# A change to a kernel

A Trainium2 kernel in raw Bass. Each change is traced through the code before it is run; then its result is given, and at the end why.

## The inputs

From the reference program:

~~~python
D_MODEL = 1024
BATCH = 1
SEQ = 256
DEPTH = 2
CHUNK = 64
Q_BLOCK = 128
NORM_EPS = 1e-6
MAX_STREAM_OFFSET = 4096
GDN_HEADS = 8
GDN_DK = 128
GDN_DV = 128
CONV_WIDTH = 4
GDN_QKV = 2 * GDN_HEADS * GDN_DK + GDN_HEADS * GDN_DV
GDN_Z = GDN_HEADS * GDN_DV
MLA_HEADS = 8
MLA_Q_LORA = 384
MLA_KV_LORA = 256
MLA_NOPE = 128
MLA_ROPE = 64
MLA_V = 128
MLA_QK_DIM = MLA_NOPE + MLA_ROPE
ROPE_BASE = 10000.0
D_FF = 4 * D_MODEL
N_BRANCHES = 2
PROJ_SIZES = (GDN_QKV, GDN_Z, GDN_HEADS, GDN_HEADS, MLA_Q_LORA, MLA_KV_LORA, MLA_ROPE, N_BRANCHES * D_MODEL)
PROJ_WIDTH = GDN_QKV + GDN_Z + 2 * GDN_HEADS + MLA_Q_LORA + MLA_KV_LORA + MLA_ROPE + N_BRANCHES * D_MODEL
kernel_name = "hybrid_gdn_mla_sandwich_trunk"
~~~

The reference program's inputs, by name, type and shape:

~~~text
x: float32 [1, 256, 1024]
positions: int32 [1, 256]
w_in: float32 [2, 1024, 6864]
conv_w: float32 [2, 4, 3072]
A_log: float32 [2, 8]
dt_bias: float32 [2, 8]
gdn_norm_w: float32 [2, 128]
q_a_norm_w: float32 [2, 384]
w_uq: float32 [2, 384, 1536]
kv_a_norm_w: float32 [2, 256]
w_ukv: float32 [2, 256, 2048]
w_branch_a: float32 [2, 1024, 1024]
w_branch_b: float32 [2, 1024, 1024]
w_out: float32 [2, 1024, 1024]
pre_mix_norm_w: float32 [2, 1024]
post_mix_norm_w: float32 [2, 1024]
pre_ffn_norm_w: float32 [2, 1024]
post_ffn_norm_w: float32 [2, 1024]
w_ff1: float32 [2, 1024, 4096]
w_ff2: float32 [2, 4096, 1024]
~~~

## The kernel

This version passes the check below. Parts that the changes do not touch are left out, as marked.

~~~python
from contextlib import ExitStack
import math
import numpy as np
import concourse.bass as bass
from concourse import mybir
F32 = mybir.dt.float32
F32R = mybir.dt.float32r
I32 = mybir.dt.int32
ALU = mybir.AluOpType
ACT = mybir.ActivationFunctionType
AX = mybir.AxisListType.X
P = 128
DEPTH, D, S = 2, 1024, 256
KD = D // P
NT = S // P
H, DK = 8, 128
ROPE, QL, KVL = 64, 384, 256
KQ, KKV = QL // P, KVL // P
EPS = 1e-6
CHUNK = 64
QKV = 3 * H * DK
# ... lines 22 to 25 left out
RING = 4
SIZES = [2 ** i for i in range(1, 7)]
PRE_MIX, POST_MIX, PRE_FFN, POST_FFN, CONV = 0, KD, 2 * KD, 3 * KD, 4 * KD
QA = CONV + 4 * (QKV // P)
KVA = QA + KQ
GDN = KVA + KKV
ALOG = GDN + 1
DTB = ALOG + H
NPRM = DTB + H
C_ID, C_UT, C_NEG, C_M1, C_LV, C_ONE, C_PERM, C_AM, C_FREQ = 0, 128, 256, 384, 512, 896, 1024, 1152, 1408
# ... lines 36 to 43 stand in the diff
            n += pieces
    return jobs, int(n)
JOBS, NPIECE = jobs_of_a_layer()
# ... lines 47 to 53 stand in the diff
def steps_through(n, job=False):
    if job:
        return sum(len(p) for _, _, p in JOBS[:n + 1])
# ... lines 57 to 59 left out
NSTEP = steps_through(NJOB - 1, job=True)
def evacs_through(j):
# ... lines 62 to 68 stand in the diff
        flush()
        if after:
            late.append((after, i))
    def flush():
        o.extend(late)
        late.clear()
    for i in range(4):
# ... lines 76 to 78 left out
        o.append(("conv", i))
        if i == 1:
# ... lines 81 to 123 stand in the diff
        if n < 4:
            job("z", n)
# ... lines 126 to 142 left out
    for i in range(4):
        job("yb", i, "hsplit")
# ... lines 145 to 161 stand in the diff
    with ExitStack() as ctx:
        base = [((nc.sbuf_base + 31) // 32) * 32]
# ... lines 164 to 173 left out
        xT = keep("xT", [P, KD, S])
# ... lines 175 to 177 left out
        cst = keep("cst", [P, NCST])
        prm_all = keep("prm_all", [P, DEPTH, NPRM])
        prm = keep("prm", [P, NPRM])
        cosT = keep("cosT", [P, S])
        sinT = keep("sinT", [P, S])
        sq = [keep(f"sq{i}", [P, 512]) for i in range(2)]
        rn = [keep(f"rn{i}", [P, 512]) for i in range(2)]
        ab_all = keep("ab_all", [P, DEPTH, KD * 16])
        ab_hi = keep("ab_hi", [P, KD * 16], F32R)
        ab_lo = keep("ab_lo", [P, KD * 16], F32R)
        sm = keep("sm", [P, 14, 32])
# ... lines 189 to 198 left out
        uh = ph("uh", [P, KD, S], 0, F32R)
# ... lines 200 to 205 left out
        DT = ph("DT", [P, 4, 4, P], 52)
        LT = ph("LT", [P, 4, 4, P], 60)
# ... lines 208 to 212 left out
        krx = ph("krx", [P, S], 81)
        kra = ph("kra", [P, S], 82)
        rl = ph("rl", [P, S], 83)
        latT = ph("latT", [P, 5, S], 84)
# ... lines 217 to 220 left out
        kn = ph("kn", [P, H, S], 111)
        kr = ph("kr", [P, S], 119)
        krz = ph("krz", [P, 2, S], 84)
        vt = ph("vt", [P, NT, H, DK], 120)
        utmp = ph("utmp", [P, KD, S], 99)
        usq = ph("usq", [P, KD, S], 107)
        abT = ph("abT", [16, S], 116)
        X = ph("X", [P, 4, 4, P], 52)
        PB = ph("PB", [P, 4, 4, 64], 32)
        qd = ph("qd", [P, H, P], 36)
# ... lines 231 to 247 left out
        fuh = ph("fuh", [P, KD, S], 0, F32R)
        ful = ph("ful", [P, KD, S], 8, F32R)
        yT = ph("yT", [P, KD, S], 120)
        futmp = ph("futmp", [P, KD, S], 16)
        fusq = ph("fusq", [P, KD, S], 24)
# ... lines 253 to 255 left out
        pos_i = ph("pos_i", [P, S], 0, I32)
        ang = ph("ang", [P, 4, S], 8)
        dense = [psum(f"dense{i}") for i in range(3)]
        side = [psum(f"side{i}") for i in range(5)]
# ... lines 260 to 263 left out
        ones = cst[:, C_ONE:C_ONE + P]
        perm = cst[:, C_PERM:C_PERM + P]
        amask = cst[:, C_AM:C_AM + S]
        def over_heads(ap, n):
            return ap.rearrange("p (a w) -> p a w", a=1).broadcast_to([P, n, ap.shape[1]])
        def along(ap, w):
            return ap.rearrange("p (n a) -> p n a", a=1).broadcast_to([P, ap.shape[1], w])
# ... lines 271 to 277 stand in the diff
        rises_per_layer = {}
        def signal(name, rises):
# ... lines 280 to 286 stand in the diff
        ab_split_lo, ab_mm, ab_z, ab_abs = (signal("ab_split_lo", 1), signal("ab_mm", 1), signal("ab_z", 2), signal("ab_abs", 1))
        ab_ex, ab_w, ab_ln, ab_rc = (signal("ab_ex", 1), signal("ab_w", 2), signal("ab_ln", 1), signal("ab_rc", 1))
        ab_sp, ab_a, ab_g, gc_mm = (signal("ab_sp", 3), signal("ab_a", 2), signal("ab_g", 1), signal("gc_mm", 1))
        gc_copied, gc_exp, conv_mid, silu_done = (signal("gc_copied", 3), signal("gc_exp", 2), signal("conv_mid", 72), signal("silu_done", 12))
# ... lines 291 to 297 stand in the diff
        x1_mask, x1_xt, x1_mm, x1_out = (signal("x1_mask", 4), signal("x1_xt", 4), signal("x1_mm", 4), signal("x1_out", 4))
        lv_p, lv_p_out, lv_v = (signal("lv_p", 24), signal("lv_p_out", 24), signal("lv_v", 24))
# ... lines 300 to 304 left out
        on_hi, on_lo, qr_mm, qr_b = (signal("on_hi", 4), signal("on_lo", 4), signal("qr_mm", 2), signal("qr_b", 4))
        qr_out, sc_mm, sm_mask, sm_max = (signal("qr_out", 2), signal("sc_mm", 6), signal("sm_mask", 6), signal("sm_max", 6))
# ... lines 307 to 313 stand in the diff
        def due(l, s, n):
            return l * rises_per_layer[s.name] + n
# ... lines 316 to 323 left out
        def piece_width(n):
            kind = next(k for k, _, p in JOBS if n in p)
            return KQ * 256 if kind == "uq" else PIECE
        def splits_wanted(j):
# ... lines 328 to 342 stand in the diff
                for s in range(RING):
                    sp.wait_ge(lo_ready, i * RING + s + 1)
                    sp.dma_start(raw[s][:], w_in[i * RING + s]).then_inc(loaded[s], 16)
            sp.wait_ge(x_by_pool, due(DEPTH, x_by_pool, 2))
            sp.wait_ge(x_by_dve, due(DEPTH, x_by_dve, 2))
            sp.dma_start(out, xT[:]).then_inc(s_out, 16)
            sp.wait_ge(s_out, 16)
        @block.tensor
        def _(pe):
            mm = nc.tensor.matmul
# ... lines 353 to 378 left out
            def job(l, j):
# ... lines 380 to 390 left out
                elif kind in ("ya", "yb", "out"):
                    a_, b_ = {"ya": (oh, ol), "yb": (ah, al), "out": (hh, hl)}[kind]
# ... lines 393 to 403 left out
                elif kind == "uq":
                    n = pieces[0]
                    piece(l, n)
                    if i == 0:
                        pe.wait_ge(lat_lo, due(l, lat_lo, 2))
                    r = chunk_products(bank, n, KKV, KQ, 256, lath, latl, True, True, KQ)
                    r.then_inc(steps_done, 1)
# ... lines 411 to 416 stand in the diff
                            o_ = bank[:, c * S:(c + 1) * S]
                            mm(o_, whi[n % RING][:, ws], lath[:, k, :], start=(k == 0), stop=False)
# ... lines 419 to 421 left out
                elif kind == "vt":
# ... lines 423 to 425 left out
                    for k in range(KKV):
                        a_, b_ = lath[:, k, t * P:(t + 1) * P], latl[:, k, t * P:(t + 1) * P]
# ... lines 428 to 440 left out
                elif kind == "ff2":
                    for h_, n in enumerate(pieces):
                        piece(l, n)
                        if i == 0:
# ... lines 445 to 451 stand in the diff
                        pe.wait_ge(squared, due(l, squared, 4 * w + c // 2 + 1))
                    r = mm(side[0][:, 0:S], ones, q_[:, c, :], start=(c == 0), stop=(c == KD - 1))
                r.then_inc(sumsq, 1)
            def ab(l, _):
                pe.wait_ge(ab_split_lo, due(l, ab_split_lo, 1))
# ... lines 457 to 464 left out
            def logits(l, _):
# ... lines 466 to 498 left out
            def nrm(l, i):
# ... lines 500 to 505 left out
                mm(side[1 + 2 * (i % 2)][:], ones, sq[i % 2][:], start=True, stop=True).then_inc(nrm_mm, 1)
            def latn(l, i):
                if i == 0:
                    pe.wait_ge(vtrans_out, due(l, vtrans_out, 4))
                    pe.wait_ge(lat_sq, due(l, lat_sq, 1))
# ... lines 511 to 519 stand in the diff
                        r = mm(side[4][:, 0:S], ones, sq_q[:, e * S:(e + 1) * S], start=(e == 0), stop=(e == 2))
                    r.then_inc(lat_mm, 1)
            def ktrans(l, half):
                pe.wait_ge(nrm_out, due(l, nrm_out, 6 + 2 * half))
                if half == 0:
                    pe.wait_ge(dec_eg, due(l, dec_eg, 1))
# ... lines 526 to 528 left out
            def decay(l, g):
                b_ = 2 * (g % 2)
                if g == 0:
                    pe.wait_ge(nrm_out, due(l, nrm_out, 8))
                    pe.wait_ge(dec_eg, due(l, dec_eg, 2))
                elif g == 1:
                    pe.wait_ge(ktrans_out, due(l, ktrans_out, 2))
                else:
                    pe.wait_ge(dec_out, due(l, dec_out, 2 * (g - 1)))
                for e, h in enumerate(heads_of(g)):
                    cols = slice(e * P, (e + 1) * P)
                    ts_ = slice(g // 2 * P, (g // 2 + 1) * P)
                    mm(side[b_][:, cols], kT[:, h, ts_], kT[:, h, ts_], start=True, stop=True)
                    r = mm(side[b_ + 1][:, cols], kT[:, h, ts_], qT[:, h, ts_], start=True, stop=True)
                r.then_inc(dec_mm, 1)
# ... lines 544 to 638 left out
            def tr(l, n):
# ... lines 640 to 645 left out
            def pv(l, n):
# ... lines 647 to 650 left out
                for e, h in enumerate(hs):
                    o_ = side[3 + n % 2][:, e * P:(e + 1) * P]
                    for kt in range(qt + 1):
# ... lines 654 to 667 stand in the diff
                for what, n in ORDER:
                    if what in do:
                        do[what](l, n)
        @block.scalar
        def _(act):
            A = nc.scalar.activation
            def copy(o_, i_):
                return A(o_, i_, ACT.Copy)
            def split_hi(l, n):
                s = n % RING
                w = piece_width(n)
                act.wait_ge(loaded[s], (l * (NPIECE // RING) + n // RING + 1) * 16)
                act.wait_ge(steps_done, l * NSTEP + steps_through(n - RING) + RING)
                copy(whi[s][:, 0:w], raw[s][:, 0:w]).then_inc(hi_ready, 1)
            def rsqrt(l, rises, n, out_, in_, scale, bias_exp):
# ... lines 683 to 705 stand in the diff
                act.wait_ge(ab_abs, due(l, ab_abs, 1))
                A(sm[:, 2, :], sm[:, 1, :], ACT.Exp, scale=-1.0).then_inc(ab_ex, 1)
                act.wait_ge(ab_w, due(l, ab_w, 1))
                A(sm[:, 4, :], sm[:, 3, :], ACT.Ln).then_inc(ab_ln, 1)
                act.wait_ge(ab_sp, due(l, ab_sp, 3))
                A(sm[:, 8, :].rearrange("p (t n) -> p t n", t=NT)[:, :, 8:16],
                  sm[:, 7, :].rearrange("p (t n) -> p t n", t=NT)[:, :, 8:16], ACT.Exp, scale=-1.0).then_inc(ab_a, 1)
# ... lines 713 to 719 stand in the diff
                if kind in ("v", "q", "k"):
                    n = j
                    dst, chunk0 = conv_place(n)
                    for c in range(2):
                        x_ = A(dst[:, 2 * (n % 4) + c, :], bank[:, c * S:(c + 1) * S], ACT.Identity,
                               scale=prm[:, CONV + 3 * (QKV // P) + chunk0 + c:CONV + 3 * (QKV // P) + chunk0 + c + 1])
                    x_.then_inc(tap0, 1)
                    if n >= 2:
                        act.wait_ge(conv_mid, due(l, conv_mid, 6 * (n - 1)))
                    copy(cb[n % 2][:], bank[:]).then_inc(act_evac, 1)
# ... lines 730 to 740 stand in the diff
                elif kind == "kn":
                    copy(kn[:, pair, :], bank[:]).then_inc(act_evac, 1)
                elif kind == "vt":
                    h0 = 4 * (i // 2)
                    copy(vt[:, i % 2, h0:h0 + 4, :], bank[:]).then_inc(act_evac, 1)
                elif kind == "z":
                    if i == 0:
# ... lines 748 to 757 stand in the diff
                A(dst, dst, ACT.Silu).then_inc(silu_done, 1)
            def vtrans(l, i):
                t, half = i // 2, i % 2
                act.wait_ge(vtrans_mm, due(l, vtrans_mm, i + 1))
                copy(vtok[:, t, 4 * half:4 * half + 4, :], side[3 + i % 2][:]).then_inc(vtrans_out, 1)
            def lnexp(l, i):
                nc.scalar.preload_act_table_set("natural_log_exp_and_others")
                if i == 0:
# ... lines 766 to 792 stand in the diff
                copy(X[:, g], side[g][:]).then_inc(x1_out, 1)
            def lvT(l, i):
                act.wait_ge(lv_t, due(l, lv_t, i + 1))
                copy(XT[:, i % 4], side[i % 4][:]).then_inc(lv_t_out, 1)
            def t_st(l, half):
                act.wait_ge(t_stm, due(l, t_stm, half + 1))
                copy(st[:, 4 * half:4 * half + 4, :], side[2 + half][:]).then_inc(t_sto, 1)
            def t_o(l, half):
# ... lines 801 to 804 left out
            def onrm(l, i):
# ... lines 806 to 809 left out
            def osplit(l, i):
# ... lines 811 to 815 left out
            def tr(l, n):
# ... lines 817 to 820 left out
            def pv(l, n):
# ... lines 822 to 825 left out
            def sig(l, _):
                nc.scalar.preload_act_table(ACT.Sigmoid)
                act.wait_ge(dve_evac, l * NDVE_EVAC + evacs_through(FIRST["gate"] + 7)[1])
                flat = gates[:].rearrange("p b c s -> p (b c s)")
                for i in range(4):
                    part = flat[:, i * 1024:(i + 1) * 1024]
                    A(part, part, ACT.Sigmoid).then_inc(sig_done, 1)
                nc.scalar.preload_act_table_set("natural_log_exp_and_others")
            def hsplit(l, i):
# ... lines 835 to 853 stand in the diff
                    for p_ in pieces:
                        split_hi(l, p_)
# ... lines 856 to 858 left out
        def _(dve):
            V = nc.vector
            TT, TS, STT = V.tensor_tensor, V.tensor_scalar, V.scalar_tensor_tensor
            dve.sem_inc(lo_ready, RING)
            dve.sem_inc(x_by_dve, 2)
            def f32(ap):
                return ap.bitcast(F32)
            def split_lo(l, n):
                s = n % RING
                w = piece_width(n)
                dve.wait_ge(hi_ready, l * NPIECE + n + 1)
                TT(wlo[s][:, 0:w], raw[s][:, 0:w], f32(whi[s][:, 0:w]), ALU.subtract).then_inc(lo_ready, 1)
# ... lines 871 to 900 stand in the diff
            def logits(l, _):
                by_t = lambda n: sm[:, n, :].rearrange("p (t n) -> p t n", t=NT)
# ... lines 903 to 905 left out
                TT(by_t(0)[:, :, 0:8], raw_[:, :, 0:8], over_t(prm[:, DTB:DTB + H]), ALU.add).then_inc(ab_z, 1)
                TS(by_t(0)[:, :, 8:16], raw_[:, :, 8:16], -1.0, None, ALU.mult).then_inc(ab_z, 1)
# ... lines 908 to 930 left out
            def conv(l, n):
# ... lines 932 to 934 left out
                for back in range(1, 4):
                    for c in range(2):
                        m = 2 * (back - 1) + c
                        y_, x_ = dst[:, 2 * (n % 4) + c, back:], cb[n % 2][:, c, 0:S - back]
                        if back > 1:
                            dve.wait_ge(conv_mid, due(l, conv_mid, 6 * n + m - 1))
                        STT(y_, x_, col(CONV + (3 - back) * (QKV // P) + chunk0 + c), y_, ALU.mult,
                            ALU.add).then_inc(conv_mid, 1)
            def dt(l, g):
                dve.wait_ge(dt_mm, due(l, dt_mm, g + 1))
                dve.wait_ge(dt_fut, due(l, dt_fut, g + 1))
                TT(DT[:, g], heads4(side[g % 3][:]), DT[:, g], ALU.add).then_inc(dt_arg, 1)
            def nrm(l, i):
# ... lines 948 to 962 stand in the diff
                    dve.wait_ge(kr_mm, due(l, kr_mm, 1))
                    TT(kr[:], side[4][:, S:2 * S], sinT[:], ALU.mult).then_inc(kr_b, 1)
                    TT(kra[:], krx[:], cosT[:], ALU.mult).then_inc(kr_b, 1)
                    dve.wait_ge(kr_b, due(l, kr_b, 2))
                    TT(kr[:], kr[:], kra[:], ALU.add).then_inc(kr_b, 1)
                    dve.wait_ge(kr_b, due(l, kr_b, 3))
                    for e in range(2):
                        TS(krz[:, e, :], kr[:], cst[:, C_FREQ + 2 + e:C_FREQ + 3 + e], None, ALU.mult).then_inc(kr_out, 1)
            def qrope(l, i):
                q_ = qr[:, 2 * i:2 * i + 2, :]
# ... lines 973 to 988 left out
            def decay(l, g):
                b_ = 2 * (g % 2)
                dve.wait_ge(dec_mm, due(l, dec_mm, g + 1))
                dve.wait_ge(dec_exp, due(l, dec_exp, g + 1))
                for e, h in enumerate(heads_of(g)):
                    beta = sm[:, 8, 16 * (g // 2) + 8 + h:16 * (g // 2) + 9 + h]
                    x_ = STT(LT[:, g, e, :], side[b_][:, e * P:(e + 1) * P], beta, DT[:, g, e, :], ALU.mult, ALU.mult)
                x_.then_inc(dec_out, 1)
                TT(AT[:, g], heads4(side[b_ + 1][:]), DT[:, g], ALU.mult).then_inc(dec_out, 1)
# ... lines 998 to 1050 left out
            def pv(l, n):
# ... lines 1052 to 1057 left out
            def job(l, j):
                kind, i, _ = JOBS[j]
                bank = dense[j % 3]
                if kind in EVAC_BY_ACT:
                    return
                dve.wait_ge(steps_done, products_done(l, j))
                pair = slice(2 * (i % 4), 2 * (i % 4) + 2)
                b2 = bank[:].rearrange("p (c s) -> p c s", c=2)
                if kind == "gate":
                    V.tensor_copy(gates[:, i // 4, pair, :], b2).then_inc(dve_evac, 1)
# ... lines 1068 to 1073 stand in the diff
                    for c in range(2):
                        x_ = TS(yT[:, 2 * i + c, :], bank[:, c * S:(c + 1) * S], col((POST_FFN if w else POST_MIX) + 2 * i + c),
                                None, ALU.mult)
                    x_.then_inc(dve_evac, 1)
                elif kind == "yb":
                    TT(hB[i % 2][:].rearrange("p (c s) -> p c s", c=2), b2, gates[:, 1, pair, :],
                       ALU.mult).then_inc(dve_evac, 1)
                    dve.wait_ge(dve_evac, l * NDVE_EVAC + evacs_through(j)[1])
                    TT(hA[:, pair, :], hA[:, pair, :], hB[i % 2][:].rearrange("p (c s) -> p c s", c=2),
                       ALU.add).then_inc(h_sum, 1)
                elif kind == "ff1":
                    TS(fr[i % 4][:], bank[:], 0.0, None, ALU.max).then_inc(dve_evac, 1)
# ... lines 1086 to 1089 left out
            def post(l, w):
                dve.wait_ge(y_r, due(l, y_r, 2 * w + 2))
                dve.wait_ge(dve_evac, l * NDVE_EVAC + evacs_through(FIRST["ff2" if w else "out"] + 3)[1])
                def times_norm(c):
                    pair = slice(2 * c, 2 * c + 2)
                    TT(yT[:, pair, :], yT[:, pair, :], over_heads(rn[0][:, 0:S], 2), ALU.mult).then_inc(y_scaled, 1)
                for c in (0, 2):
# ... lines 1097 to 1099 left out
                    pair = slice(2 * c + 2, 2 * c + 4)
                    TT(xT[:, pair, :], xT[:, pair, :], yT[:, pair, :], ALU.add).then_inc(x_by_dve, 1)
            def fsplit(l, i):
# ... lines 1103 to 1114 stand in the diff
                ins.then_inc(s_trig, 1)
                dve.wait_ge(s_trig, n_[0])
# ... lines 1117 to 1124 left out
            for dst, shift, add in ((0, 0.25, 0.5 * math.pi), (1, 0.0, 0.0)):
# ... lines 1126 to 1130 left out
                step(STT(A_(dst), A_(3), -t3, A_(dst), ALU.mult, ALU.add))
                step(TS(A_(dst), A_(dst), add, None, ALU.add))
# ... lines 1133 to 1138 stand in the diff
                        split_lo(l, p_)
                    if what in do:
                        do[what](l, n)
        @block.gpsimd
        def _(pool):
            G = nc.gpsimd.tensor_tensor
            def nrm(l, i):
# ... lines 1146 to 1149 left out
                G(sq[i % 2][:], src, src, ALU.mult).then_inc(nrm_sq, 1)
            def dt(l, g):
# ... lines 1152 to 1164 stand in the diff
                pool.wait_ge(x1_mask, due(l, x1_mask, g + 1))
                G(XT[:, g], over_heads(ident, 4), XT[:, g], ALU.subtract).then_inc(x1_xt, 1)
            def onrm(l, i):
# ... lines 1168 to 1172 left out
            def osplit(l, i):
# ... lines 1174 to 1176 left out
                G(o_, o_, zs[:, 2 * i:2 * i + 2, :].rearrange("p c s -> p (c s)"), ALU.mult).then_inc(on_z, 1)
            def fsplit(l, i):
                pool.wait_ge(dve_evac, l * NDVE_EVAC + evacs_through(FIRST["ff1"] + i)[1])
                G(fr[i % 4][:], fr[i % 4][:], fr[i % 4][:], ALU.mult).then_inc(f_sq, 1)
            def post(l, w):
                for c in (0, 2):
# ... lines 1183 to 1190 stand in the diff
                    if what in do:
                        do[what](l, n)
# ... lines 1193 to 1199 left out
    for lv, s in enumerate(SIZES):
# ... lines 1201 to 1211 left out
def blocks(w, k0, kn_, cols):
    a = w[k0 * P:(k0 + kn_) * P][:, cols]
    return a.reshape(kn_, P, -1).transpose(1, 0, 2).reshape(P, -1)
def lay_out_weights(w_in, w_uq, w_ukv, w_a, w_b, w_out, w_ff1, w_ff2):
# ... lines 1216 to 1221 left out
    pieces = []
    for lyr in range(DEPTH):
        def wide(w, cols, kd=KD):
            for h_ in range(kd // 4):
                pieces.append(blocks(w, 4 * h_, 4, cols))
        for start in (v0, q0, k0):
            for i in range(4):
                wide(w_in[lyr], start + 256 * i + r(256))
        krope = kr0 + r(ROPE)
# ... lines 1231 to 1236 stand in the diff
                cols = np.concatenate([(2 * i + e) * per_head + r(DK) for e in range(2)])
            else:
# ... lines 1239 to 1248 stand in the diff
        for w in (w_a, w_b, w_out):
            for i in range(4):
# ... lines 1251 to 1256 left out
def lay_out_params(p):
    out = []
    for lyr in range(DEPTH):
        cols = [p[n][lyr].reshape(-1, P).T for n in ("pre_mix_norm_w", "post_mix_norm_w", "pre_ffn_norm_w", "post_ffn_norm_w")]
# ... lines 1261 to 1263 left out
        out.append(np.concatenate(cols, axis=1))
    return np.ascontiguousarray(np.stack(out, axis=1))
# ... lines 1266 to 1286 left out
~~~

## The check

Each version is built for the chip and then run in the instruction-level simulator with its race detector on. The run must end, and the outputs must be finite and agree with the reference within bounds. A version can fail by a data race, a semaphore race, a deadlock, NaN or inf, wrong values, a read of memory that it has not written, or a refusal by the build. The simulator fills memory that was never written with NaN and refuses most reads of bytes that still belong to an earlier tile.

## Change 1, to the kernel above

~~~diff
--- before.py
+++ after.py
@@ -36,8 +36,8 @@
 NCST = C_FREQ + 4
 def jobs_of_a_layer():
     jobs, n = [], 0
-    for kind, count, pieces in (("v", 4, 2), ("q", 4, 2), ("k", 4, 2), ("lat", 3, 2), ("uq", 6, 1), ("kn", 4, 0.5),
-                                ("vt", 4, 0.5), ("z", 4, 2), ("gate", 8, 2), ("ya", 4, 2), ("yb", 4, 2),
+    for kind, count, pieces in (("v", 4, 2), ("q", 4, 2), ("k", 4, 2), ("lat", 3, 2), ("kn", 4, 0.5), ("vt", 4, 0.5),
+                                ("uq", 6, 1), ("z", 4, 2), ("gate", 8, 2), ("ya", 4, 2), ("yb", 4, 2),
                                 ("out", 4, 2), ("ff1", 16, 2), ("ff2", 4, 8)):
         for i in range(count):
             jobs.append((kind, i, list(range(int(n), max(int(n) + 1, int(n + pieces))))))
@@ -47,7 +47,7 @@
 FIRST = {}
 for _j, (_k, _i, _p) in enumerate(JOBS):
     FIRST.setdefault(_k, _j)
-EVAC_BY_ACT = {"v", "q", "k", "lat", "uq", "kn", "vt", "z"}
+EVAC_BY_ACT = {"v", "q", "k", "uq", "kn", "vt", "z"}
 NJOB = len(JOBS)
 NACT_EVAC = sum(k in EVAC_BY_ACT for k, _, _ in JOBS)
 NDVE_EVAC = NJOB - NACT_EVAC
@@ -62,7 +62,7 @@
     mine = JOBS[j][0] in EVAC_BY_ACT
     return mine, sum((k in EVAC_BY_ACT) == mine for k, _, _ in JOBS[:j + 1])
 def schedule():
-    o = [("start", 0), ("pre", 0)]
+    o = [("start", 0), ("sq", 0), ("sq", 1), ("sq", 2), ("sq", 3), ("norm", 0)]
     late = []
     def job(kind, i, after=None):
         o.append(("job", FIRST[kind] + i))
@@ -81,43 +81,49 @@
             o += [("logits", 0), ("silu", 0)]
         if i:
             late.append(("silu", i))
-        if i == 2:
+        if i == 3:
             o.append(("gc", 0))
     for i in range(4):
         job("q", i)
         o.append(("conv", 4 + i))
         late.append(("silu", 4 + i))
-        o += [("vtrans", i), ("dt", i)]
+        if i:
+            o += [("vtrans", i - 1), ("dt", i - 1)]
     for i in range(4):
         job("k", i)
         o.append(("conv", 8 + i))
         late.append(("silu", 8 + i))
-    flush()
-    o.append(("lnexp", 0))
-    for i in range(8):
-        o.append(("nrm", i))
-        flush()
-        if i in (1, 3, 5):
-            job("lat", i // 2)
-            late.append(("latn", i // 2))
-    fill = [("uq", i) for i in range(6)] + [("kn", i) for i in range(4)] + [("vt", i) for i in range(4)]
-    o += [("ktrans", 0), ("ktrans", 1)]
+        if i == 0:
+            o += [("vtrans", 3), ("dt", 3)]
+    job("lat", 0)
+    o += [("lnexp", 0), ("nrm", 0), ("nrm", 1)]
+    job("lat", 1)
+    o += [("nrm", 2), ("latn", 0), ("nrm", 3)]
+    job("lat", 2)
+    o += [("nrm", 4), ("nrm", 5)]
+    job("kn", 0)
+    o += [("nrm", 6), ("nrm", 7)]
+    job("kn", 1)
+    o += [("latn", 1), ("ktrans", 0)]
+    job("kn", 2)
+    o.append(("ktrans", 1))
+    job("kn", 3)
     for g in range(4):
         o.append(("decay", g))
-        job(*fill.pop(0)) if g < 2 else None
+        job("vt", g)
     for g in range(4):
         o.append(("x1", g))
+        if g == 1:
+            job("uq", 0)
     for lv in range(len(SIZES)):
         for step in ("lvP", "lvV", "lvT"):
             for g in range(4):
                 o.append((step, lv * 4 + g))
-            if fill and step != "lvT":
-                kind, i = fill.pop(0)
-                job(kind, i)
-                if kind == "uq" and i >= 4:
-                    late.append(("qrope", i - 4))
+            if step == "lvP" and lv < 5:
+                job("uq", 1 + lv)
+                if lv >= 3:
+                    late.append(("qrope", lv - 3))
     flush()
-    assert not fill
     steps = ("t_v0", "t_st", "t_ks", "t_v1", "t_o")
     for n, step in enumerate(steps):
         o += [(step, 0), (step, 1)]
@@ -145,17 +151,17 @@
     flush()
     for i in range(4):
         job("out", i)
-        late.append(("ysum", i))
-    flush()
-    o += [("post", 0), ("pre", 1)]
+        if i in (1, 2):
+            o.append(("yadd", i - 1))
+    o += [("ysum", 0), ("post", 0), ("sq", 4), ("sq", 5), ("sq", 6), ("sq", 7), ("norm", 1)]
     for i in range(16):
         job("ff1", i, "fsplit")
     flush()
     for i in range(4):
         job("ff2", i)
-        late.append(("ysum", 4 + i))
-    flush()
-    o.append(("post", 1))
+        if i in (1, 2):
+            o.append(("yadd", 1 + i))
+    o += [("ysum", 1), ("post", 1)]
     return o
 ORDER = schedule()
 def build(nc, x_in, pos_in, w_in, ab_in, prm_in, cst_in, out):
@@ -271,7 +277,7 @@
         def S_(name):
             return ctx.enter_context(nc.semaphore(name))
         loaded = [S_(f"loaded{i}") for i in range(RING)]
-        s_in, s_out = S_("s_in"), S_("s_out")
+        s_tab, s_in, s_out = S_("s_tab"), S_("s_in"), S_("s_out")
         s_trig, s_trig_a = S_("s_trig"), S_("s_trig_a")
         hi_ready, lo_ready, steps_done = S_("hi_ready"), S_("lo_ready"), S_("steps_done")
         act_evac, dve_evac = S_("act_evac"), S_("dve_evac")
@@ -280,7 +286,7 @@
             s = S_(name)
             rises_per_layer[s.name] = rises
             return s
-        weighted, x_by_pool, x_by_dve = (signal("weighted", 2), signal("x_by_pool", 4), signal("x_by_dve", 4))
+        x_by_pool, x_by_dve, y_add = (signal("x_by_pool", 4), signal("x_by_dve", 4), signal("y_add", 4))
         prm_ready, squared, sumsq, rnorm = (signal("prm_ready", 1), signal("squared", 8), signal("sumsq", 2), signal("rnorm", 4))
         pre_scaled, u_hi, u_lo, ab_split_hi = (signal("pre_scaled", 8), signal("u_hi", 8), signal("u_lo", 8), signal("ab_split_hi", 1))
         ab_t, ab_t_copied = (signal("ab_t", 1), signal("ab_t_copied", 1))
@@ -291,7 +297,7 @@
         tap0, dt_fut, dt_mm, dt_arg = (signal("tap0", 12), signal("dt_fut", 4), signal("dt_mm", 4), signal("dt_arg", 4))
         vtrans_mm, vtrans_out, nrm_sq, nrm_mm = (signal("vtrans_mm", 4), signal("vtrans_out", 4), signal("nrm_sq", 8), signal("nrm_mm", 8))
         nrm_r, nrm_out, lat_sq, lat_mm = (signal("nrm_r", 16), signal("nrm_out", 8), signal("lat_sq", 3), signal("lat_mm", 2))
-        lat_r, lat_norm, lat_hi, lat_lo = (signal("lat_r", 4), signal("lat_norm", 5), signal("lat_hi", 2), signal("lat_lo", 2))
+        lat_r, lat_norm, lat_hi, lat_lo = (signal("lat_r", 4), signal("lat_norm", 2), signal("lat_hi", 2), signal("lat_lo", 2))
         kr_mm, kr_b, kr_out, ktrans_mm = (signal("kr_mm", 1), signal("kr_b", 3), signal("kr_out", 2), signal("ktrans_mm", 2))
         ktrans_out, dec_mm, dec_exp = (signal("ktrans_out", 2), signal("dec_mm", 4), signal("dec_exp", 4))
         dec_eg, dec_out, qd_out = (signal("dec_eg", 2), signal("dec_out", 8), signal("qd_out", 2))
@@ -307,7 +313,7 @@
         sm_sub, sm_exp, sm_sum, sm_rec = (signal("sm_sub", 6), signal("sm_exp", 6), signal("sm_sum", 6), signal("sm_rec", 6))
         sm_out, tr_mm, tr_out, pv_mm = (signal("sm_out", 6), signal("tr_mm", 6), signal("tr_out", 6), signal("pv_mm", 6))
         pv_hi, pv_lo, sig_done, h_sum = (signal("pv_hi", 6), signal("pv_lo", 6), signal("sig_done", 4), signal("h_sum", 4))
-        h_hi, h_lo, y_sq, y_mm = (signal("h_hi", 4), signal("h_lo", 4), signal("y_sq", 8), signal("y_mm", 8))
+        h_hi, h_lo, y_sq, y_mm = (signal("h_hi", 4), signal("h_lo", 4), signal("y_sq", 8), signal("y_mm", 2))
         y_r, y_scaled, f_sq = (signal("y_r", 4), signal("y_scaled", 8), signal("f_sq", 16))
         f_hi, f_lo = (signal("f_hi", 16), signal("f_lo", 16))
         block = ctx.enter_context(nc.Block())
@@ -328,15 +334,15 @@
             return min(JOBS[j][2][-1] + RING + (JOBS[j][0] not in ("uq", "kn", "vt")), NPIECE)
         splits_at, seen = [], 0
         for what, n in ORDER:
-            goal = RING if what == "start" else splits_wanted(n) if what == "job" else seen
+            goal = splits_wanted(n) if what == "job" else {("start", 0): 1, ("sq", 2): 2, ("norm", 0): 3}.get((what, n), seen)
             splits_at.append(range(seen, max(seen, goal)))
             seen = max(seen, goal)
         assert seen == NPIECE
         @block.sync
         def _(sp):
+            sp.dma_start(pos_i[:], pos_in).then_inc(s_tab, 16)
+            sp.dma_start(cst[:], cst_in).then_inc(s_tab, 16)
             sp.dma_start(xT[:], x_in).then_inc(s_in, 16)
-            sp.dma_start(pos_i[:], pos_in).then_inc(s_in, 16)
-            sp.dma_start(cst[:], cst_in).then_inc(s_in, 16)
             sp.dma_start(prm_all[:], prm_in).then_inc(s_in, 16)
             sp.dma_start(ab_all[:], ab_in).then_inc(s_in, 16)
             with sp.Fori(0, DEPTH * NPIECE // RING) as i:
@@ -411,6 +417,8 @@
                 elif kind == "kn":
                     n = pieces[0]
                     piece(l, n)
+                    if i == 0:
+                        pe.wait_ge(lat_lo, due(l, lat_lo, 1))
                     for c in range(2):
                         for k in range(KKV):
                             ws = slice(k * 512 + ((i % 2) * 2 + c) * P, k * 512 + ((i % 2) * 2 + c + 1) * P)
@@ -445,7 +453,7 @@
                             pe.wait_ge(f_lo, due(l, f_lo, 2 * h_ + 2))
                         r = chunk_products(bank, n, 4 * h_, 4, 256, fh, fl, h_ == 0, h_ == 7, KF)
                         r.then_inc(steps_done, 1)
-            def pre(l, w):
+            def norm(l, w):
                 q_ = fusq if w else usq
                 for c in range(KD):
                     if c % 2 == 0:
@@ -511,9 +519,9 @@
                     for e in range(2):
                         r = mm(side[4][:, 0:S], ones, sq_kv[:, e * S:(e + 1) * S], start=(e == 0), stop=(e == 1))
                     r.then_inc(lat_mm, 1)
-                elif i == 2:
+                else:
                     pe.wait_ge(lat_r, due(l, lat_r, 1))
-                    pe.wait_ge(act_evac, l * NACT_EVAC + evacs_through(FIRST["lat"] + 2)[1])
+                    pe.wait_ge(dve_evac, l * NDVE_EVAC + evacs_through(FIRST["lat"] + 2)[1])
                     mm(side[4][:, S:2 * S], perm, krx[:], start=True, stop=True).then_inc(kr_mm, 1)
                     pe.wait_ge(lat_sq, due(l, lat_sq, 3))
                     for e in range(3):
@@ -654,14 +662,16 @@
                         p_ = PT[n % 2][:, (e * (qt + 1) + kt) * P:(e * (qt + 1) + kt + 1) * P]
                         r = mm(o_, vt[:, kt, h, :], p_, start=(kt == 0), stop=(kt == qt))
                 r.then_inc(pv_mm, 1)
-            def ysum(l, i):
-                w, c = divmod(i, 4)
-                pe.wait_ge(y_sq, due(l, y_sq, i + 1))
-                for e in range(2):
-                    r = mm(side[1][:, 0:S], ones, sq[i % 2][:, e * S:(e + 1) * S], start=(c == 0 and e == 0),
-                           stop=(c == 3 and e == 1))
+            def ysum(l, w):
+                pe.wait_ge(y_add, due(l, y_add, 2 * w + 2))
+                for n in range(2):
+                    if n:
+                        pe.wait_ge(y_sq, due(l, y_sq, 4 * w + 4))
+                    for e in range(2):
+                        r = mm(side[1][:, 0:S], ones, sq[n][:, e * S:(e + 1) * S], start=(n == 0 and e == 0),
+                               stop=(n == 1 and e == 1))
                 r.then_inc(y_mm, 1)
-            do = dict(pre=pre, ab=ab, logits=logits, dt=dt, job=job, gc=gc, vtrans=vtrans, nrm=nrm, latn=latn, ktrans=ktrans, decay=decay, x1=x1,
+            do = dict(norm=norm, ab=ab, logits=logits, dt=dt, job=job, gc=gc, vtrans=vtrans, nrm=nrm, latn=latn, ktrans=ktrans, decay=decay, x1=x1,
                       lvP=lvP, lvV=lvV, lvT=lvT, t_v0=t_v0, t_st=t_st, t_ks=t_ks, t_v1=t_v1, t_o=t_o, onrm=onrm,
                       sc=sc, tr=tr, pv=pv, ysum=ysum, qrope=qrope)
             with pe.Fori(0, DEPTH) as l:
@@ -683,23 +693,24 @@
                 A(out_, in_, ACT.Ln, scale=scale, bias=eps_col).then_inc(rises, 1)
                 act.wait_ge(rises, due(l, rises, 2 * n + 1))
                 A(out_, out_, ACT.Exp, scale=-0.5, bias=bias_exp).then_inc(rises, 1)
-            def start(l, _):
-                act.wait_ge(prm_ready, due(l, prm_ready, 1))
-                copy(ab_hi[:], ab_all[:, l, :]).then_inc(ab_split_hi, 1)
-                A(sm[:, 12, 0:H], prm[:, ALOG:ALOG + H], ACT.Exp).then_inc(ab_a, 1)
-            def pre(l, w):
-                t_, u_, q_ = (futmp, fuh, fusq) if w else (utmp, uh, usq)
-                for c in range(4):
-                    pair = slice(2 * c, 2 * c + 2)
-                    x_pair = x_by_dve if c % 2 else x_by_pool
-                    act.wait_ge(x_pair, due(l, x_pair, 1 + 2 * w + c // 2))
-                    A(q_[:, pair, :], xT[:, pair, :], ACT.Square).then_inc(squared, 1)
+            def sq_(l, n):
+                w, c = divmod(n, 4)
+                pair = slice(2 * c, 2 * c + 2)
+                x_pair = x_by_dve if c % 2 else x_by_pool
+                act.wait_ge(x_pair, due(l, x_pair, 1 + 2 * w + c // 2))
+                A((fusq if w else usq)[:, pair, :], xT[:, pair, :], ACT.Square).then_inc(squared, 1)
+            def norm(l, w):
+                t_, u_ = (futmp, fuh) if w else (utmp, uh)
                 act.wait_ge(sumsq, due(l, sumsq, w + 1))
                 rsqrt(l, rnorm, w, rn[1][:, 0:S], side[0][:, 0:S], 1.0 / D, 0.0)
                 for c in range(4):
                     pair = slice(2 * c, 2 * c + 2)
                     act.wait_ge(pre_scaled, due(l, pre_scaled, 4 * w + c + 1))
                     copy(u_[:, pair, :], t_[:, pair, :]).then_inc(u_hi, 1)
+                if w == 0:
+                    act.wait_ge(prm_ready, due(l, prm_ready, 1))
+                    copy(ab_hi[:], ab_all[:, l, :]).then_inc(ab_split_hi, 1)
+                    A(sm[:, 12, 0:H], prm[:, ALOG:ALOG + H], ACT.Exp).then_inc(ab_a, 1)
             def logits(l, _):
                 act.wait_ge(ab_z, due(l, ab_z, 2))
                 A(sm[:, 1, :], sm[:, 0, :], ACT.Abs).then_inc(ab_abs, 1)
@@ -713,7 +724,7 @@
             def job(l, j):
                 kind, i, _ = JOBS[j]
                 bank = dense[j % 3]
-                if kind not in EVAC_BY_ACT and kind not in ("out", "ff2"):
+                if kind not in EVAC_BY_ACT and kind not in ("lat", "out", "ff2"):
                     return
                 act.wait_ge(steps_done, products_done(l, j))
                 pair = slice(2 * i, 2 * i + 2)
@@ -730,11 +741,8 @@
                 elif kind == "lat":
                     if i < 2:
                         A(sq_kv[:] if i == 0 else sq_q[:, 0:512], bank[:], ACT.Square).then_inc(lat_sq, 1)
-                        copy(latT[:, pair, :], bank[:]).then_inc(act_evac, 1)
                     else:
                         A(sq_q[:, 512:768], bank[:, 0:S], ACT.Square).then_inc(lat_sq, 1)
-                        copy(latT[:, 4, :], bank[:, 0:S])
-                        copy(krx[:], bank[:, S:2 * S]).then_inc(act_evac, 1)
                 elif kind == "uq":
                     dst = qn[:, pair, :] if i < 4 else qr[:, 2 * (i - 4):2 * (i - 4) + 2, :]
                     copy(dst, bank[:]).then_inc(act_evac, 1)
@@ -748,10 +756,10 @@
                         act.wait_ge(qd_out, due(l, qd_out, 2))
                     A(zs[:, pair, :], bank[:], ACT.Silu).then_inc(act_evac, 1)
                 elif kind in ("out", "ff2"):
-                    n = i + (4 if kind == "ff2" else 0)
+                    w = kind == "ff2"
                     if i >= 2:
-                        act.wait_ge(y_mm, due(l, y_mm, n - 1))
-                    A(sq[i % 2][:], bank[:], ACT.Square).then_inc(y_sq, 1)
+                        act.wait_ge(y_add, due(l, y_add, 2 * w + i - 1))
+                    A(sq[min(i, 1)][:], bank[:], ACT.Square).then_inc(y_sq, 1)
             def silu(l, n):
                 dst = conv_place(n)[0][:, 2 * (n % 4):2 * (n % 4) + 2, :]
                 act.wait_ge(conv_mid, due(l, conv_mid, 6 * (n + 1)))
@@ -766,27 +774,25 @@
                     act.wait_ge(gc_copied, due(l, gc_copied, 3))
                     A(sm[:, 11, :], sm[:, 9, :], ACT.Exp).then_inc(gc_exp, 1)
                     A(sm[:, 13, :], sm[:, 10, :], ACT.Exp).then_inc(gc_exp, 1)
-                    act.wait_ge(vtrans_mm, due(l, vtrans_mm, 4))
-                    for g, bank in ((2, side[2]), (3, side[0])):
-                        act.wait_ge(dt_arg, due(l, dt_arg, g + 1))
-                        A(qd[:, 4 * (g - 2):4 * (g - 1), :], bank[:], ACT.Exp).then_inc(dec_eg, 1)
-                    for g in range(4):
-                        A(DT[:, g], DT[:, g], ACT.Exp).then_inc(dec_exp, 1)
             def nrm(l, i):
                 act.wait_ge(nrm_mm, due(l, nrm_mm, i + 1))
                 if i >= 2:
                     act.wait_ge(nrm_out, due(l, nrm_out, i - 1))
                 rsqrt(l, nrm_r, i, rn[i % 2][:], side[1 + 2 * (i % 2)][:], 1.0, lnscale_col if i < 4 else 0.0)
-            def latn(l, i):
-                if i == 1:
-                    return
-                n = 0 if i == 0 else 1
+                if i in (2, 3):
+                    act.wait_ge(vtrans_mm, due(l, vtrans_mm, 4))
+                    act.wait_ge(dt_arg, due(l, dt_arg, i + 1))
+                    A(qd[:, 4 * (i - 2):4 * (i - 1), :], side[2 if i == 2 else 0][:], ACT.Exp).then_inc(dec_eg, 1)
+            def decay(l, g):
+                act.wait_ge(dt_arg, due(l, dt_arg, g + 1))
+                A(DT[:, g], DT[:, g], ACT.Exp).then_inc(dec_exp, 1)
+            def latn(l, n):
                 act.wait_ge(lat_mm, due(l, lat_mm, n + 1))
                 if n:
-                    act.wait_ge(lat_norm, due(l, lat_norm, 2))
+                    act.wait_ge(lat_norm, due(l, lat_norm, 1))
                 rsqrt(l, lat_r, n, rl[:], side[4][:, 0:S], 1.0 / (QL if n else KVL), 0.0)
                 a_, b_ = (2, 5) if n else (0, 2)
-                act.wait_ge(lat_norm, due(l, lat_norm, 5 if n else 2))
+                act.wait_ge(lat_norm, due(l, lat_norm, n + 1))
                 copy(lath[:, a_:b_, :], latT[:, a_:b_, :]).then_inc(lat_hi, 1)
             def x1(l, g):
                 act.wait_ge(x1_mm, due(l, x1_mm, g + 1))
@@ -835,19 +841,19 @@
                 act.wait_ge(h_sum, due(l, h_sum, i + 1))
                 copy(hh[:, 2 * i:2 * i + 2, :], hA[:, 2 * i:2 * i + 2, :]).then_inc(h_hi, 1)
             def post(l, w):
-                act.wait_ge(y_mm, due(l, y_mm, 4 * w + 4))
+                act.wait_ge(y_mm, due(l, y_mm, w + 1))
                 rsqrt(l, y_r, w, rn[0][:, 0:S], side[1][:, 0:S], 1.0 / D, 0.0)
             def fsplit(l, i):
                 act.wait_ge(f_sq, due(l, f_sq, i + 1))
                 copy(fh[:, 2 * i:2 * i + 2, :], fr[i % 4][:]).then_inc(f_hi, 1)
-            do = dict(start=start, pre=pre, logits=logits, job=job, silu=silu, vtrans=vtrans, lnexp=lnexp, nrm=nrm, latn=latn,
-                      x1=x1, lvT=lvT, t_st=t_st, t_o=t_o, onrm=onrm, osplit=osplit, sc=sc, tr=tr, pv=pv, sig=sig,
+            do = dict(sq=sq_, norm=norm, logits=logits, job=job, silu=silu, vtrans=vtrans, lnexp=lnexp, nrm=nrm, latn=latn,
+                      decay=decay, x1=x1, lvT=lvT, t_st=t_st, t_o=t_o, onrm=onrm, osplit=osplit, sc=sc, tr=tr, pv=pv, sig=sig,
                       hsplit=hsplit, post=post, fsplit=fsplit)
-            act.wait_ge(s_in, 5 * 16)
             act.wait_ge(s_trig, 12)
             A(cosT[:], ang[:, 0, :], ACT.Sin).then_inc(s_trig_a, 1)
             act.wait_ge(s_trig, 20)
             A(sinT[:], ang[:, 1, :], ACT.Sin).then_inc(s_trig_a, 1)
+            act.wait_ge(s_in, 3 * 16)
             with act.Fori(0, DEPTH) as l:
                 nc.scalar.preload_act_table_set("natural_log_exp_and_others")
                 for (what, n), pieces in zip(ORDER, splits_at):
@@ -871,30 +877,28 @@
             def col(n):
                 return prm[:, n:n + 1]
             def start(l, _):
-                dve.wait_ge(x_by_pool, due(l, x_by_pool, 2))
                 V.tensor_copy(prm[:], prm_all[:, l, :]).then_inc(prm_ready, 1)
-                dve.wait_ge(ab_split_hi, due(l, ab_split_hi, 1))
-                TT(ab_lo[:], ab_all[:, l, :], f32(ab_hi[:]), ALU.subtract).then_inc(ab_split_lo, 1)
-            def pre(l, w):
+            def norm(l, w):
                 t_, uh_, ul_ = (futmp, fuh, ful) if w else (utmp, uh, ul)
                 dve.wait_ge(prm_ready, due(l, prm_ready, 1))
                 dve.wait_ge(x_by_pool, due(l, x_by_pool, 2 + 2 * w))
                 dve.wait_ge(x_by_dve, due(l, x_by_dve, 2 + 2 * w))
-                for c in range(KD):
-                    x_ = TS(t_[:, c, :], xT[:, c, :], col((PRE_FFN if w else PRE_MIX) + c), None, ALU.mult)
-                x_.then_inc(weighted, 1)
-                dve.wait_ge(weighted, due(l, weighted, w + 1))
                 dve.wait_ge(rnorm, due(l, rnorm, 2 * w + 2))
                 def low(c):
                     pair = slice(2 * c, 2 * c + 2)
                     dve.wait_ge(u_hi, due(l, u_hi, 4 * w + c + 1))
                     TT(ul_[:, pair, :], t_[:, pair, :], f32(uh_[:, pair, :]), ALU.subtract).then_inc(u_lo, 1)
                 for c in range(4):
-                    pair = slice(2 * c, 2 * c + 2)
-                    TT(t_[:, pair, :], t_[:, pair, :], over_heads(rn[1][:, 0:S], 2), ALU.mult).then_inc(pre_scaled, 1)
+                    for e in (2 * c, 2 * c + 1):
+                        x_ = STT(t_[:, e, :], xT[:, e, :], col((PRE_FFN if w else PRE_MIX) + e), rn[1][:, 0:S], ALU.mult,
+                                 ALU.mult)
+                    x_.then_inc(pre_scaled, 1)
                     if c >= 1:
                         low(c - 1)
                 low(3)
+                if w == 0:
+                    dve.wait_ge(ab_split_hi, due(l, ab_split_hi, 1))
+                    TT(ab_lo[:], ab_all[:, l, :], f32(ab_hi[:]), ALU.subtract).then_inc(ab_split_lo, 1)
             def ab(l, _):
                 dve.wait_ge(ab_t, due(l, ab_t, 1))
                 V.tensor_copy(abT[:], side[1][0:16, 0:S]).then_inc(ab_t_copied, 1)
@@ -948,15 +952,11 @@
                 dst = [qT, kT][i // 4][:, 2 * (i % 4):2 * (i % 4) + 2, :]
                 dve.wait_ge(nrm_r, due(l, nrm_r, 2 * i + 2))
                 TT(dst, dst, rn[i % 2][:].rearrange("p (c s) -> p c s", c=2), ALU.mult).then_inc(nrm_out, 1)
-            def latn(l, i):
-                if i == 1:
-                    return
-                n = 0 if i == 0 else 1
+            def latn(l, n):
                 a_, b_ = (2, 5) if n else (0, 2)
                 dve.wait_ge(lat_r, due(l, lat_r, 2 * n + 2))
-                for c in range(a_, b_):
-                    STT(latT[:, c, :], latT[:, c, :], col(QA + c - 2 if n else KVA + c), rl[:], ALU.mult,
-                        ALU.mult).then_inc(lat_norm, 1)
+                dve.wait_ge(dve_evac, l * NDVE_EVAC + evacs_through(FIRST["lat"] + 2 * n)[1])
+                TT(latT[:, a_:b_, :], latT[:, a_:b_, :], over_heads(rl[:], b_ - a_), ALU.mult).then_inc(lat_norm, 1)
                 dve.wait_ge(lat_hi, due(l, lat_hi, n + 1))
                 TT(latl[:, a_:b_, :], latT[:, a_:b_, :], f32(lath[:, a_:b_, :]), ALU.subtract).then_inc(lat_lo, 1)
                 if n:
@@ -1068,6 +1068,14 @@
                 elif kind == "ya":
                     dve.wait_ge(sig_done, due(l, sig_done, 4))
                     TT(hA[:, pair, :], b2, gates[:, 0, pair, :], ALU.mult).then_inc(dve_evac, 1)
+                elif kind == "lat":
+                    dve.wait_ge(lat_sq, due(l, lat_sq, i + 1))
+                    for c in range(2 if i < 2 else 1):
+                        x_ = TS(latT[:, 2 * i + c, :], bank[:, c * S:(c + 1) * S], col(KVA + c if i == 0 else QA + 2 * i - 2 + c),
+                                None, ALU.mult)
+                    if i == 2:
+                        x_ = V.tensor_copy(krx[:], bank[:, S:2 * S])
+                    x_.then_inc(dve_evac, 1)
                 elif kind in ("out", "ff2"):
                     w = kind == "ff2"
                     dve.wait_ge(y_sq, due(l, y_sq, 4 * w + i + 1))
@@ -1103,12 +1111,12 @@
                 dve.wait_ge(f_hi, due(l, f_hi, i + 1))
                 TT(fl[:, 2 * i:2 * i + 2, :], fr[i % 4][:].rearrange("p (c s) -> p c s", c=2),
                    f32(fh[:, 2 * i:2 * i + 2, :]), ALU.subtract).then_inc(f_lo, 1)
-            do = dict(start=start, pre=pre, ab=ab, logits=logits, gc=gc, dt=dt, conv=conv, nrm=nrm, latn=latn, qrope=qrope, ktrans=ktrans,
+            do = dict(start=start, norm=norm, ab=ab, logits=logits, gc=gc, dt=dt, conv=conv, nrm=nrm, latn=latn, qrope=qrope, ktrans=ktrans,
                       decay=decay, lvP=lvP, lvV=lvV, t_v0=t_v0, t_v1=t_v1, t_ks=t_ks, onrm=onrm, osplit=osplit, sc=sc, pv=pv, job=job,
                       hsplit=hsplit, post=post, fsplit=fsplit)
             V.memset(eps_col, EPS).then_inc(s_trig, 1)
             V.memset(lnscale_col, math.log(DK ** -0.5)).then_inc(s_trig, 1)
-            dve.wait_ge(s_in, 5 * 16)
+            dve.wait_ge(s_tab, 2 * 16)
             n_ = [2]
             def step(ins):
                 n_[0] += 1
@@ -1133,6 +1141,7 @@
                 step(TS(A_(dst), A_(dst), PI_BELOW, -PI_BELOW, ALU.min, ALU.max))
             dve.wait_ge(s_trig_a, 2)
             step(TS(sinT[:], sinT[:], cst[:, C_FREQ + 1:C_FREQ + 2], None, ALU.mult))
+            dve.wait_ge(s_in, 3 * 16)
             with dve.Fori(0, DEPTH) as l:
                 for (what, n), pieces in zip(ORDER, splits_at):
                     for p_ in pieces:
@@ -1152,13 +1161,18 @@
                 pool.wait_ge(gc_copied, due(l, gc_copied, 1))
                 gc_m = sm[:, 9, 16 * (g // 2) + 4 * (g % 2):16 * (g // 2) + 4 * (g % 2) + 4]
                 G(DT[:, g], over_heads(future, 4), along(gc_m, P), ALU.subtract).then_inc(dt_fut, 1)
-            def latn(l, i):
-                if i == 2:
+            def latn(l, n):
+                if n == 1:
                     for half in range(2):
                         hs = slice(4 * half, 4 * half + 4)
                         pool.wait_ge(dec_eg, due(l, dec_eg, half + 1))
                         pool.wait_ge(nrm_out, due(l, nrm_out, 4))
                         G(qd[:, hs, :], qT[:, hs, P:2 * P], qd[:, hs, :], ALU.mult).then_inc(qd_out, 1)
+            def yadd(l, n):
+                pool.wait_ge(y_sq, due(l, y_sq, 4 * (n // 2) + n % 2 + 2))
+                if n % 2:
+                    pool.wait_ge(y_add, due(l, y_add, n))
+                G(sq[0][:], sq[0][:], sq[1][:], ALU.add).then_inc(y_add, 1)
             def x1(l, g):
                 pool.wait_ge(dec_out, due(l, dec_out, 2 * g + 2))
                 G(XT[:, g], LT[:, g], over_heads(below1, 4), ALU.mult).then_inc(x1_mask, 1)
@@ -1183,8 +1197,9 @@
                     pair = slice(2 * c, 2 * c + 2)
                     pool.wait_ge(y_scaled, due(l, y_scaled, 4 * w + c + 1))
                     G(xT[:, pair, :], xT[:, pair, :], yT[:, pair, :], ALU.add).then_inc(x_by_pool, 1)
-            do = dict(nrm=nrm, dt=dt, latn=latn, x1=x1, onrm=onrm, osplit=osplit, fsplit=fsplit, post=post)
-            pool.wait_ge(s_in, 5 * 16)
+            do = dict(yadd=yadd, nrm=nrm, dt=dt, latn=latn, x1=x1, onrm=onrm, osplit=osplit, fsplit=fsplit, post=post)
+            pool.wait_ge(s_tab, 2 * 16)
+            pool.wait_ge(s_in, 3 * 16)
             pool.sem_inc(x_by_pool, 2)
             with pool.Fori(0, DEPTH) as l:
                 for what, n in ORDER:
@@ -1231,6 +1246,10 @@
         wide(w_in[lyr], ckv0 + r(256))
         wide(w_in[lyr], cq0 + r(256))
         wide(w_in[lyr], np.concatenate([cq0 + 256 + r(128), krope, krope]))
+        for part in range(2):
+            for half in range(2):
+                cols = np.concatenate([(4 * half + e) * 2 * DK + part * DK + r(DK) for e in range(4)])
+                pieces.append(blocks(w_ukv[lyr], 0, KKV, cols))
         per_head = DK + ROPE
         for i in range(6):
             if i < 4:
@@ -1239,10 +1258,6 @@
                 cols = np.concatenate([(4 * (i - 4) + e) * per_head + DK + r(ROPE) for e in range(4)])
             p_ = blocks(w_uq[lyr], 0, KQ, cols)
             pieces.append(np.pad(p_, ((0, 0), (0, PIECE - p_.shape[1]))))
-        for part in range(2):
-            for half in range(2):
-                cols = np.concatenate([(4 * half + e) * 2 * DK + part * DK + r(DK) for e in range(4)])
-                pieces.append(blocks(w_ukv[lyr], 0, KKV, cols))
         for start, count in ((z0, 4), (g0, 8)):
             for i in range(count):
                 wide(w_in[lyr], start + 256 * i + r(256))
~~~

### Trace

1. The hunks, in order:
   - `jobs_of_a_layer`: kn and vt go before uq. `EVAC_BY_ACT` loses lat.
   - `schedule`: pre splits into sq 0..7 and norm. gc, vtrans, dt, lat, latn, kn, vt, uq and qrope move. `yadd` joins, and `ysum` runs once per w.
   - Semaphores: `s_tab` and `y_add` are new, `weighted` goes, `lat_norm` is 2 and `y_mm` is 2.
   - Split goals change, and the input DMAs split over `s_tab` and `s_in`.
   - PE: kn gains a `lat_lo` wait. latn waits on `dve_evac` for `krx`. ysum reads sq[0] and sq[1] into side[1].
   - ACT: `start` merges into norm, exps move into nrm 2/3 and decay, lat only squares, and out/ff2 use sq[min(i,1)].
   - DVE: start loses waits, norm becomes a fused STT, and lat evacuates to `latT` and `krx`.
   - Pool: `yadd`, latn(1) and prologue waits. Host: w_ukv blocks go before w_uq.

2. Piece numbers. Three convolution kinds use 24 pieces and lat uses 24..29. kn starts at n=30, 30.5, 31, 31.5, giving pieces 30,30,31,31. vt gets 32,32,33,33, uq 34..39 and z 40..47. The host appends lat, four w_ukv blocks (k half 0, k half 1, v half 0, v half 1), then six uq. The kn slice `(i % 2) * 2 + c` of a 512-wide block picks heads 2i+c, and vt i//2 picks the half. The values match.

3. Can the ring stall? Goals: lat 2 wants 29+4+1=34, so piece 33 waits for lat 2's own product, which PE issues without ACT's later work. kn 2 wants 35: piece 34 waits for both kn products on piece 30. vt 0 wants 36 and waits for kn 3. uq 0 wants 38 and waits for vt 3. z 0 wants 46 and waits for z 0 itself. At the start the goals are 1, 2, 3, then 6 at job v 0. DVE walks the same `splits_at` even where `do` has no sq, so hi and lo pair up. No wait points ahead.

4. lat evacuation. ACT squares the bank and raises `lat_sq`. DVE does `dve.wait_ge(lat_sq, due(l, lat_sq, i + 1))`, writes `latT`, and raises `dve_evac`. The two engines are thus never in one bank together, and reuse after DVE's rise also covers ACT's read. Weights: i=0 uses KVA+0,1; i=1 QA+0,1 for chunks 2,3; i=2 QA+2 for chunk 4. The last rise follows the `krx` copy. `evacs_through` recounts lat as DVE's, so gate, out and ff2 targets shift consistently. The caller lines in PE's bank wait are left out.

5. Does DVE read its own `latT` too early? The Trainium skill's VectorE page says a same-engine read after write needs a semaphore. `dve.wait_ge(dve_evac, ... FIRST["lat"] + 2 * n)` stands before the multiply: lat 0 for n=0, lat 2 for n=1. The latter also covers `krx`. ACT copies after `lat_norm` n+1. `rl` is rewritten for n=1 only after `lat_norm` 1. `krz` shares KiB 84 with `latT`, but is written after `lat_hi` 2 and after the subtraction. Closed.

6. side[4]: latn(1) waits `lat_r` 1, the end of the first Ln read, before writing. PE later writes columns 0:S while DVE might read S:2S. DVE reaches that read only after `lat_hi` 2, which follows `lat_mm` 2, so the bank is quiet.

7. kn 0 and kn 1 now run before latn(1). kn reads only chunks 0,1 of `lath` and `latl`; `pe.wait_ge(lat_lo, due(l, lat_lo, 1))` covers them. uq keeps the wait for 2. kn occupies KiB 111..118 and vt 120..127. Overlap with `usq` and `abT` is with buffers consumed before kn is written. Addresses of `sq_kv` and `sq_q` are left out. No printed line places a live buffer there.

8. Moved exps. nrm(2) and nrm(3) wait `vtrans_mm` 4 and `dt_arg` 3 and 4, then read side[2] and side[0] into qd. PE ktrans waits `dec_eg` 1 and decay waits `dec_eg` 2 before reusing banks. Pool latn(1) multiplies after both. decay(g) on ACT raises `dec_exp` g+1 before DVE's decay(g) waits for it. ACT reaches X, which lies on DT, only in x1, after all four decays. ACT's silu 11 is flushed by job lat 0, before `lnexp`.

9. sq and norm. The STT writes t_ from xT and rn[1] after `rnorm`; `weighted` is not needed because no intermediate is read. `low(c)` waits `u_hi`, which followed `pre_scaled`. ACT gives four u_hi, then ab_hi; DVE gives low(3), then waits `ab_split_hi`. No cycle. The prm copy lost its pool wait: printed readers are DVE itself and ACT's convolution-era reads, which are upstream of the layer's end.

10. Prologue. s_tab is waited at 32, its total; s_in at 48, its total. Neither is met partially, unlike a shared count that the DMA page warns about. ACT waits only s_in, yet PE reads `ones` after ACT's squares. ACT passed `s_trig` 20, raised by DVE after s_tab 32, so cst is ordered by that chain. Pool waits both. pos_i at KiB 0 and ang at 8 are consumed before uh and ul are written, through pre_scaled, DVE's `s_trig` wait in each `step` and its wait for `s_trig_a` 2.

11. Output norm, w=0. Out 0 writes sq[0], out 1 sq[1], y_sq 2. yadd(0) sums, y_add 1. Out 2 waits y_add 1 and writes sq[1]; yadd(1) waits y_sq 3 and y_add 1. Out 3 waits y_add 2. PE waits y_add 2 for sq[0] and y_sq 4 for sq[1]. For w=1: yadd(2) waits y_sq 6, yadd(3) y_sq 7 and y_add 3; PE waits 4 and 8. All four squares are counted once, and `y_mm` rises once per w, matching w+1. ACT's post waits it before sq is reused.

12. qrope(0) now comes after lvP of level 4 and qrope(1) after the levels. Could it meet a bank or scratch use of lvV or t_v0? Those lines are left out, as are qrope's. The order is the same on PE and DVE, so nothing printed shows a fault. Likewise gc and vtrans/dt shift equally on every engine, and dt(3) still precedes nrm(0).

13. Forecast: no fault follows from the printed lines. The riskiest new access is the reuse of sq[1] by out 2 and out 3, closed by `act.wait_ge(y_add, due(l, y_add, 2 * w + i - 1))`. Next is DVE's `latT` read-back, closed by the `dve_evac` wait. The remaining risk is aliasing or bank use in unprinted lines, most of all around earlier kn/vt and later qrope. A pass is expected.

Verdict before the run: it passes the check (chance of passing: 77 in 100).

### Result

The version passed the check.

## Why change 1 passed

A near version failed with a data race:

~~~text
RaceCondition: Single-core race (core 0)
READ(latl_99) without proper synchronization with prior op WRITE(latl_99) which is DVE instruction #165, but this READ is only synchronized with DVE instructions through #164.
Prior Instruction I-7630 : DVE TensorTensor wait:S[lat_hi]>=R[DVE_tmp_7209] out=[dt.float32r@latl_99_set:[[1280, 128], [1, 512]]] in=[dt.float32@latT_97_set:[[1280, 128], [1, 512]], dt.float32@lath_98_set:[[1280, 128], [1, 512]]] op=AluOpType.subtract  update:S[lat_lo]++1
[cut]
~~~

From that version to this one:

~~~diff
--- before.py
+++ after.py
@@ -418,4 +418,6 @@
                     n = pieces[0]
                     piece(l, n)
+                    if i == 0:
+                        pe.wait_ge(lat_lo, due(l, lat_lo, 1))
                     for c in range(2):
                         for k in range(KKV):
@@ -840,5 +842,5 @@
                 copy(hh[:, 2 * i:2 * i + 2, :], hA[:, 2 * i:2 * i + 2, :]).then_inc(h_hi, 1)
             def post(l, w):
-                act.wait_ge(y_mm, due(l, y_mm, 4 * w + 4))
+                act.wait_ge(y_mm, due(l, y_mm, w + 1))
                 rsqrt(l, y_r, w, rn[0][:, 0:S], side[1][:, 0:S], 1.0 / D, 0.0)
             def fsplit(l, i):
~~~

The rule comes from the code's own semaphores: a cross-engine read needs a wait that covers the write. kn multiplies `lath` and `latl` chunks 0 and 1. In the earlier kernel uq stood ahead of kn and vt on PE, and its `pe.wait_ge(lat_lo, due(l, lat_lo, 2))` protected them too. The change puts both ahead of uq, so that cover is gone. The new line under `if i == 0`, `pe.wait_ge(lat_lo, due(l, lat_lo, 1))`, replaces it.

One rise is enough. DVE's latn(0) writes `latl[:, 0:2, :]`, which needs only lat 0, and raises `lat_lo` once per n. Chunks 2 to 4 serve uq, which still waits for 2. kn 1 to 3 and vt follow kn 0 on PE and inherit the wait. No cycle forms, because latn(0) precedes kn 0 in ORDER.

The near version lacked this wait. It differs in one more line: ACT's post still waited for `y_mm` at `4 * w + 4`, while `y_mm` now rises once per w. In layer 0 that asks for 4 rises when only 1 can have come, so post could not pass. That is a separate fault, which the message does not report and which the second hunk removes. The message names DVE instruction #165, I-7630, a subtract into `latl` with 512 elements of a 1280-element row: exactly chunks 0 and 1, with update `lat_lo`. The reader was ordered only through #164, one instruction short. The message does not print the reader; it is likely a kn matmul taking `latl`.

The trace in hindsight. The forecast was right. Step 7 decided it: kn reads only chunks 0 and 1, and the `lat_lo` wait for 1 covers them while uq keeps 2. Two steps are loose in detail, without effect on the verdict. Step 8 says that Pool's latn(1) multiplies after both `dec_eg` rises, but half 0 waits only for the first, which covers its own half of `qd`. Step 9 leaves out a printed reader of `prm`: ACT's exp of `prm[:, ALOG:ALOG + H]` in norm(0), which waits for `prm_ready`. Step 11 did check the second repaired line, since it matches `y_mm` to w+1. Recounted: kn on pieces 30, 30, 31, 31, vt on 32, 32, 33, 33, uq on 34..39; goals 34, 35, 36, 38 and 46; `s_tab` 32 and `s_in` 48; `y_sq` 2, 3, 6, 7 with `y_add` 1 to 4. Step 13 ranked `sq[1]` reuse as riskiest, whereas the near run broke at kn's read. Steps 4, 7 and 12 rested partly on left-out lines: PE's bank wait, the `sq_kv` and `sq_q` addresses, and the qrope and lvV bodies. The pass settles those doubts for the simulator; the chip was not run.

To carry over. When jobs are reordered on one engine, check which semaphore waits the later job had inherited from the job that used to precede it, and match the required count to the exact slices it reads.
